# A change to a kernel

A Trainium2 kernel in Tile. Each change is traced through the code before it is run; then its result is given, and at the end why.

## The inputs

From the reference program:

~~~python
D_MODEL = 1024
BATCH = 1
SEQ = 256
DEPTH = 1
N_MEM = 256
EPS = 1e-6
MIX_WIDTH = D_MODEL
M_HEADS = 4
M_WIDTH = MIX_WIDTH // 2
M_DV = M_WIDTH // M_HEADS
M_DK = M_DV // 2
CONV_K = 4
CHUNK = 64
F_BIAS_LO = 3.0
F_BIAS_HI = 6.0
A_HEADS = 4
A_DV = 128
A_WIDTH = A_HEADS * A_DV
Q_LORA = 256
KV_LORA = 128
NOPE_DIM = 128
ROPE_DIM = 64
A_QK = NOPE_DIM + ROPE_DIM
ROPE_THETA = 10000.0
Q_BLOCK = 128
IN_SPLITS = (M_WIDTH, M_WIDTH, M_WIDTH, M_HEADS, M_HEADS, Q_LORA, KV_LORA, ROPE_DIM)
IN_COLS = sum(IN_SPLITS)
X_HEADS = 4
X_HD = 128
X_WIDTH = X_HEADS * X_HD
D_FF = 4 * D_MODEL
N_META = 16
ATT_HEADS = 8
ATT_KV_HEADS = 2
ATT_HEAD_DIM = 64
WINDOW = 128
WINDOW_CHUNKS = WINDOW // CHUNK
GLA_HEADS = 4
GLA_DK = 64
GLA_DV = 128
GLA_GATE_RANK = 16
GLA_GATE_TEMP = 16.0
D_FF_2 = 2816
ATT_Q = ATT_HEADS * ATT_HEAD_DIM
ATT_KV = ATT_KV_HEADS * ATT_HEAD_DIM
GLA_QK = GLA_HEADS * GLA_DK
GLA_V = GLA_HEADS * GLA_DV
_drawn_inputs = setup_inputs
def setup_inputs(seed=0):
    out = dict(first_inputs(seed))
    for name, value in second_inputs(seed + 1).items():
        if name != "x":
            out[name + "_2"] = value
    return out
def setup_inputs(seed=0):
    import zlib
    import numpy as np
    out = dict(_drawn_inputs(seed))
    spreads = {}
    factors = {'conv_b': 5.226,
     'b_igate': 64.0,
     'm_out_g': 7.969,
     'cq_norm_g': 5.137,
     'ckv_norm_g': 3.007,
     'qk_norm_q': 4.508,
     'qk_norm_k': 5.397,
     'a_out_g': 4.573,
     'norm_x_g': 8.0,
     'norm_mem_g': 8.0,
     'xq_norm_g': 8.0,
     'xk_norm_g': 8.0,
     'norm_ffn_g': 3.607,
     'ffn1_norm_2': 8.0,
     'mix_norm_2': 7.394,
     'gla_gate_b_2': 6.749,
     'gla_out_norm_2': 29.878,
     'att_sinks_2': 8.0,
     'ffn2_norm_2': 33.053}
    for name, (base, spread) in spreads.items():
        noise = np.random.default_rng([zlib.crc32(name.encode()), seed]).standard_normal(out[name].shape)
        drawn = base * np.exp(spread * noise) if base else spread * noise
        out[name] = __import__('jax').numpy.asarray(drawn.astype(out[name].dtype))
    for name, factor in factors.items():
        out[name] = (out[name] * factor).astype(out[name].dtype)
    return out
~~~

## The kernel

This version passes the check below. Parts that the changes do not touch are left out, as marked.

~~~python
import math
from contextlib import ExitStack
import numpy as np
import concourse.bass as bass
import concourse.tile as tile
from concourse import mybir
from concourse._compat import with_exitstack
F32 = mybir.dt.float32
F32R = mybir.dt.float32r
BF16 = mybir.dt.bfloat16
I32 = mybir.dt.int32
AF = mybir.ActivationFunctionType
ALU = mybir.AluOpType
AX = mybir.AxisListType
P = 128
D = 1024
KD = D // P
T = 256
NM = 16
TM = T + NM
EPS = 1e-6
FF1 = 4096 // P
FF2 = 2816 // P
NEG = -1.0e30
HALF = 8
GROUP = 16
WARM = 11
LAST = 2
ROPE_INV = [float(1.0 / (10000.0 ** (i / 32.0))) for i in range(32)]
def _schedule():
    out = []
    def fm(name, nk, cols, rows=None):
        for k in range(nk):
            out.append((name, rows[k] if rows else k, cols, 1))
    def tm(name, nk, c0, n=512):
        for k in range(nk):
            out.append((name, k, [(c0, n, 0)], n // P))
    def col(c0):
        return [(c0, P, 0)]
    for k in range(KD):
        out.append(("w_in", k, [(1544, 384, 0), (1928, 64, 384), (1536, 8, 448)], 4))
    for m in range(4):
        fm("w_in", KD, col(m * P))
    tm("w_in", KD, 512)
    for k in range(2):
        out.append(("w_uq", k, [(h * 192, P, h * P) for h in range(4)], 4))
    for k in range(2):
        out.append(("w_uq", k, [(h * 192 + 128, 64, h * 64) for h in range(4)], 2))
# ... lines 49 to 98 left out
SCHED = _schedule()
NTILES = sum(b[3] for b in SCHED)
def _groups():
    sizes = [4, 4, 8, 8, 8]
    left = NTILES - sum(sizes)
    while left > 0:
        sizes.append(min(GROUP, left))
        left -= sizes[-1]
    return sizes
GROUPS = _groups()
_PARAMS = [
# ... lines 110 to 115 left out
def _columns(parts):
    at, n = {}, 0
    for name, w in parts:
        at[name] = (n, w)
        n += w
    return at, n
ROWCOL, NROW = _columns([("gq", 64), ("gk", 64), ("inv", 32)])
C2COL, NC2 = _columns([("reset", 2 * TM), ("gmask", P)])
B1COL, NB1 = _columns([("identb", P), ("causal", P)])
PCOL, NPAR = _columns(_PARAMS)
B2COL, NB2 = _columns([("slopes", 8 * P), ("dist0", NM + P), ("dist1", TM)])
@with_exitstack
def two_block_kernel(
    ctx: ExitStack,
    tc: tile.TileContext,
    x_t: bass.AP,
    mem_t: bass.AP,
    meta_t: bass.AP,
    pos: bass.AP,
    params: bass.AP,
    ident_c: bass.AP,
    rowpar: bass.AP,
    consts2: bass.AP,
    bconsts1: bass.AP,
    bconsts2: bass.AP,
    wqk_m: bass.AP,
    gate_w: bass.AP,
    final_g: bass.AP,
    wstream: bass.AP,
    out: bass.AP,
):
    nc = tc.nc
    V, S, G, PE = nc.vector, nc.scalar, nc.gpsimd, nc.tensor
    cpool = ctx.enter_context(tc.tile_pool(name="cpool", bufs=1))
    wraw = ctx.enter_context(tc.tile_pool(name="wraw", bufs=3))
    wsplit = ctx.enter_context(tc.tile_pool(name="wsplit", bufs=3))
    res = ctx.enter_context(tc.tile_pool(name="res", bufs=2))
    act = ctx.enter_context(tc.tile_pool(name="act", bufs=2))
    tmp = ctx.enter_context(tc.tile_pool(name="tmp", bufs=2))
    ps_l = ctx.enter_context(tc.tile_pool(name="ps_l", bufs=4, space=bass.MemoryType.PSUM))
    ps_a = ctx.enter_context(tc.tile_pool(name="ps_a", bufs=4, space=bass.MemoryType.PSUM))
    def lin():
        return ps_l.tile([P, 512], F32, tag="lin", name="lin")
    def aux():
        return ps_a.tile([P, 512], F32, tag="aux", name="aux")
    def f512(tag="f512", bufs=8):
        return tmp.tile([P, 512], F32, tag=tag, name=tag, bufs=bufs)
    def f256():
        return tmp.tile([P, TM], F32, tag="f256", name="f256", bufs=8)
    xT = res.tile([P, KD, TM], F32, tag="res", name="xT")
    par = cpool.tile([P, NPAR], F32, name="par")
    nc.sync.dma_start(out=xT[:, 0:2, 0:T], in_=x_t[:, 0:2, :])
    nc.sync.dma_start(out=par, in_=params)
    def pc(name, i=0, n=1):
        c0, _ = PCOL[name]
        return par[:, c0 + i:c0 + i + n]
    def load(pool, src, dt, name):
        t = pool.tile([P, src.shape[1]], dt, name=name)
        nc.sync.dma_start(out=t, in_=src)
        return t
    def part(t, cols, name):
        c0, w = cols[name]
        return t[:, c0:c0 + w]
    ones = cpool.tile([P, P], F32, name="ones")
    V.memset(ones, 1.0)
    halfpi = cpool.tile([P, 1], F32, name="halfpi")
    V.memset(halfpi, math.pi / 2)
    warm = cpool.tile([P, 1], F32, name="warm")
    S.activation(warm, ones[:, 0:1], AF.Exp)
    class Stream:
        def __init__(self):
            self.pending, self.chunks = [], []
            self.g = self.off = self.at = self.end = 0
        def load(self):
            if self.g >= len(GROUPS):
                return False
            n = GROUPS[self.g]
            t = wraw.tile([P, GROUP * P], F32, tag="raw", name="raw")
            nc.sync.dma_start(
                out=t[:, 0:n * P],
                in_=wstream[self.off:self.off + n * P * P].rearrange("(p c) -> p c", p=P),
            )
            for i in range(0, n, HALF):
                self.pending.append((t, i, min(HALF, n - i)))
            self.g += 1
            self.off += n * P * P
            return True
        def convert(self):
            while len(self.pending) < 4 and self.load():
                pass
            t, i, n = self.pending.pop(0)
            hi = wsplit.tile([P, HALF * P], F32R, tag="whi", name="whi")
            lo = wsplit.tile([P, HALF * P], F32R, tag="wlo", name="wlo")
            raw = t[:, i * P:(i + n) * P]
            S.copy(hi[:, 0:n * P], raw)
            V.tensor_sub(lo[:, 0:n * P], raw, hi[:, 0:n * P].bitcast(F32))
            self.chunks.append((self.end, hi, lo))
            self.end += n
        def get(self, w=1):
            while self.end < min(self.at + w + 2 * HALF, NTILES):
                self.convert()
            while len(self.chunks) > 1 and self.chunks[1][0] <= self.at:
                self.chunks.pop(0)
            s, hi, lo = self.chunks[0]
            c = slice((self.at - s) * P, (self.at - s + w) * P)
            self.at += w
            return hi[:, c], lo[:, c]
    W = Stream()
    def mm(o, a, b, start, stop, **kw):
        PE.matmul(o, a, b, start=start, stop=stop, **kw)
    ps = aux()
    for i in range(WARM):
        mm(ps[:, 0:P], ones, ones, True, True)
    def fm(ps, hi, lo, nk, t0=0, n=T):
        for k in range(nk):
            wh, wl = W.get()
            xh, xl = hi[:, k, t0:t0 + n], lo[:, k, t0:t0 + n]
            mm(ps, wh, xh, k == 0, False)
            mm(ps, wh, xl, False, False)
            mm(ps, wl, xh, False, k == nk - 1)
    def tmk(ps, xh, xl, wh, wl, start, stop):
        mm(ps, xh, wh, start, False)
        mm(ps, xh, wl, False, False)
        mm(ps, xl, wh, False, stop)
    def tm2(pss, hi, lo, nk, n=512):
        for k in range(nk):
            wh, wl = W.get(4)
            for i in range(2):
                t = slice(i * P, (i + 1) * P)
                tmk(pss[i][:, 0:n], hi[:, k, t], lo[:, k, t], wh[:, 0:n], wl[:, 0:n], k == 0, k == nk - 1)
    def split(hi, lo, src, g):
        S.activation(hi, src, AF.Copy, scale=g)
        V.scalar_tensor_tensor(lo, src, g, hi.bitcast(F32), ALU.mult, ALU.subtract)
    al = 0.375 ** 0.2
    be = (0.375 * al) ** 0.2
    seed = 1597463007.0 + math.log2(be) * 2.0 ** 23
    def rsqrt(y, v):
        w = v.shape[1]
        s = tmp.tile([P, 3, 32], F32, tag="rsq", name="rsq", bufs=4)
        a, b, u = (s[:, i, 0:w] for i in range(3))
        V.tensor_scalar(a.bitcast(I32), v.bitcast(I32), -0.5, seed, ALU.mult, ALU.add)
        for c, o in ((be, a), (al, y)):
            V.tensor_mul(b, a, a)
            V.tensor_mul(u, b, v)
            V.scalar_tensor_tensor(b, u, -10.0 / 3.0 * c * c, u, ALU.add, ALU.mult)
            V.scalar_tensor_tensor(o, b, 5.0 * c ** 4, a, ALU.add, ALU.mult)
    def rstd_cols(y, ss, n):
        v = tmp.tile([P, 16], F32, tag="rsv", name="rsv", bufs=4)[:, 0:ss.shape[1]]
        V.tensor_scalar(v, ss, 1.0 / n, EPS, ALU.mult, ALU.add)
        rsqrt(y, v)
    def rows(ps, cols):
        w = ps.shape[1]
        for i in range(0, w, P):
            n = min(P, w - i)
            c = i // P
            PE.transpose(ps[:, i:i + n], cols[0:n, c:c + 1].to_broadcast([n, P]), ident[0:n, 0:n])
    class RowNorm:
        def __init__(self, n):
            self.n, self.acc = n, None
        def add(self, src):
            sq = f256()[:, 0:self.n]
            S.activation(sq, src, AF.Square)
            if self.acc is not None:
                V.tensor_add(sq, self.acc, sq)
            self.acc = sq
        def done(self):
            n = self.n
            nt = (n + P - 1) // P
            ps = aux()
            if n % P:
                V.memset(ps[:, 0:nt], 1.0)
            for i in range(nt):
                w = min(P, n - i * P)
                mm(ps[0:w, i:i + 1], self.acc[:, i * P:i * P + w], ones[:, 0:1], True, True)
            c = tmp.tile([P, 3], F32, tag="rc", name="rc", bufs=3)[:, 0:nt]
            rstd_cols(c, ps[:, 0:nt], D)
            return c
    def row_tile(c, n):
        rb = tmp.tile([P, TM], F32, tag="rb", name="rb")[:, 0:n]
        ps = aux()
        rows(ps[:, 0:n], c)
        S.copy(rb, ps[:, 0:n])
        return rb
    def token_rstd(src, c):
        sq = []
        for k in range(0, KD, 2):
            q = f512()
            S.activation(q.rearrange("p (a t) -> p a t", a=2), src[:, k:k + 2], AF.Square)
            sq.append(q)
        V.tensor_add(sq[0], sq[0], sq[1])
        V.tensor_add(sq[2], sq[2], sq[3])
        V.tensor_add(sq[0], sq[0], sq[2])
        ps = aux()
        for i in range(2):
            for a in range(2):
                mm(ps[:, i:i + 1], sq[0][:, a * T + i * P:a * T + (i + 1) * P], ones[:, 0:1], a == 0, a == 1)
        rstd_cols(c, ps[:, 0:2], D)
    def act_pair(n):
        a = act.tile([P, KD, TM], F32R, tag="ah", name="ah")
        b = act.tile([P, KD, TM], F32R, tag="al", name="al")
        return a[:, :, 0:n], b[:, :, 0:n]
    def flat(t):
        return t.rearrange("p a t -> p (a t)")
    def pipeline(items):
        items, active = list(items), []
        while items or active:
            if items:
                active.append(items.pop(0))
            for g in list(active):
                if next(g, False) is False:
                    active.remove(g)
    def bc(ap, n):
        return ap.unsqueeze(1).to_broadcast([ap.shape[0], n, ap.shape[1]])
# ... lines 329 to 333 left out
    ident = cpool.tile([P, P], F32, name="ident")
    nc.sync.dma_start(out=ident, in_=ident_c)
    hi, lo = act_pair(T)
    pss = [lin(), lin()]
    nl = 456
    rbc = cpool.tile([P, 2], F32, name="rbc")
# ... lines 340 to 343 left out
        wh, wl = W.get(4)
# ... lines 345 to 347 left out
    rb = row_tile(rbc, T)
    xst = ExitStack()
    xp = xst.enter_context(tc.tile_pool(name="xp", bufs=1))
    kx = xp.tile([P, 4, T], F32, name="kx")
    mix = ExitStack()
    mp = mix.enter_context(tc.tile_pool(name="mp", bufs=1))
    mt = mix.enter_context(tc.tile_pool(name="mt", bufs=2))
# ... lines 355 to 357 left out
    posi = mp.tile([P, 2], I32, name="posi")
    nc.sync.dma_start(out=posi, in_=pos)
    wqk = mp.tile([P, 4, P], F32, name="wqk")
    nc.sync.dma_start(out=wqk, in_=wqk_m)
    def head_sums(o, z):
        a = z.shape[1]
        sq = f512()[:, 0:a * T]
        S.activation(sq.rearrange("p (a t) -> p a t", a=a), z, AF.Square)
        for i in range(2 * a):
            mm(o[:, i:i + 1], sq[:, i * P:(i + 1) * P], ones[:, 0:1], True, True)
    def head_squares(o, src):
        sq = f512()
        S.activation(sq, src, AF.Square)
        V.tensor_reduce(o, sq.rearrange("p (a e) -> p a e", a=o.shape[1]), AX.X, ALU.add)
    def to_heads(dst, src, r, g):
        z = f512()
        V.tensor_tensor(z.rearrange("p (h e) -> p h e", h=4), src.rearrange("p (h e) -> p h e", h=4),
                        r.unsqueeze(2).to_broadcast([P, 4, P]), ALU.mult)
        ps = aux()
        for h in range(4):
            PE.transpose(ps[:, h * P:(h + 1) * P], z[:, h * P:(h + 1) * P], ident)
        S.activation(dst, ps.rearrange("p (h t) -> p h t", h=4), AF.Copy, scale=g)
    seg = ((0, 256), (256, 128), (384, 64))
    rl = mp.tile([P, 2, 3], F32, name="rl")
    ssl = mp.tile([P, 2, 3], F32, name="ssl")
    for i in range(2):
        sq = f512()[:, 0:448]
        S.activation(sq, pss[i][:, 0:448], AF.Square)
        for m, (c0, n) in enumerate(seg):
            V.tensor_reduce(ssl[:, i, m:m + 1], sq[:, c0:c0 + n], AX.X, ALU.add)
    r2 = mp.tile([P, 2], F32, name="r2")
    V.tensor_mul(r2, rbc, rbc)
    for m, (c0, n) in enumerate(seg):
        V.scalar_tensor_tensor(ssl[:, :, m], ssl[:, :, m], 1.0 / n, r2, ALU.mult, ALU.mult)
    V.tensor_scalar(flat(ssl), flat(ssl), EPS, None, ALU.add)
    rsqrt(flat(rl), flat(ssl))
    V.tensor_tensor(rl, rl, rbc.unsqueeze(2).to_broadcast([P, 2, 3]), ALU.mult)
    lath = mp.tile([P, 3, T], F32R, tag="sh0", name="lath")
    latl = mp.tile([P, 3, T], F32R, tag="sh1", name="latl")
    gt = mp.tile([P, 2, 8], F32, name="gt")
    krz = mp.tile([P, 2, 64], F32, name="krz")
# ... lines 399 to 410 left out
    def rstd_after(y, ss, n, r, g=1.0):
        a = ss.shape[1]
        v = tmp.tile([P, 16], F32, tag="rav", name="rav").rearrange("p (a i) -> p a i", i=2)[:, 0:a]
        r2 = tmp.tile([P, 2], F32, tag="ra2", name="ra2")
        V.tensor_mul(r2, r, r)
        V.scalar_tensor_tensor(v, ss, 1.0 / n, bc(r2, a), ALU.mult, ALU.mult)
        V.tensor_scalar(v, v, EPS, None, ALU.add)
        rsqrt(flat(y), flat(v))
        V.scalar_tensor_tensor(y, y, g, bc(r, a), ALU.mult, ALU.mult)
    bi, bf = pc("b_gates", 0)[0:4], pc("b_gates", 1)[0:4]
    ga = mp.tile([4, T], F32, name="ga")
    gb = f256()[0:4, 0:T]
    rowB = mp.tile([4, T], F32, name="rowB")
    rowZ = mp.tile([4, T], F32, name="rowZ")
    rowM = mp.tile([4, T], F32, name="rowM")
    rowm = ga
    ps = aux()
# ... lines 428 to 431 left out
    S.activation(ga, gf, AF.Abs, bias=bf)
    S.activation(ga, ga, AF.Exp, scale=-1.0)
    S.activation(ga, ga, AF.Ln, bias=ones[0:4, 0:1])
# ... lines 435 to 440 left out
    ps = aux()
# ... lines 442 to 444 left out
    zc = mp.tile([P, 4, 4], F32, name="zc")
    em = mp.tile([P, 2, 4], F32, name="em")
    V.tensor_copy(flat(zc), ps[:, 0:16])
    S.activation(flat(em), ps[:, 16:24], AF.Exp, scale=-1.0)
    dT = mp.tile([P, 4, 384], F32, name="dT")
    for h in range(4):
        ps = aux()
# ... lines 452 to 457 left out
    qm = mp.tile([P, 2, T], F32, name="qm")
    km = mp.tile([P, 2, T], F32, name="km")
    ubuf = res.tile([P, KD, TM], F32, tag="res", name="ubuf")
# ... lines 461 to 463 left out
        ps = lin()
# ... lines 465 to 471 left out
        S.activation(th, y, AF.Tanh, scale=0.5)
# ... lines 473 to 480 left out
    posf = mp.tile([P, 2], F32, name="posf")
    trig = mp.tile([P, 4, 2, 32], F32, name="trig")
# ... lines 483 to 498 left out
    S.activation(cosT, kk, AF.Sin, scale=-1.0, bias=halfpi)
    rope_cos, rope_sin = {}, {}
    for name in ("gq", "gk"):
        g = part(rowp, ROWCOL, name)
        tc_ = rope_cos[name] = mp.tile([P, 2, 64], F32, name="cos" + name)
        ts_ = rope_sin[name] = mp.tile([P, 2, 64], F32, name="sin" + name)
# ... lines 505 to 508 left out
    def rope(z, name, n):
        a = f512()[:, 0:128 * n].rearrange("p (i h d) -> p i h d", i=2, h=n)
        b = f512()[:, 0:128 * n].rearrange("p (i h d) -> p i h d", i=2, h=n)
        V.tensor_tensor(a, z, rope_cos[name].unsqueeze(2).to_broadcast([P, 2, n, 64]), ALU.mult)
        for o in (0, 32):
            V.tensor_tensor(b[:, :, :, o:o + 32], z[:, :, :, 32 - o:64 - o],
                            rope_sin[name][:, :, o:o + 32].unsqueeze(2).to_broadcast([P, 2, n, 32]), ALU.mult)
        return a, b
    v1 = mp.tile([P, 2, 4, P + 1], F32, name="v1")
    G.memset(v1[:, :, :, P:P + 1], 1.0)
    pss = [lin(), lin()]
# ... lines 520 to 522 left out
    hm = mp.tile([P, 2, 4, P], F32, name="hm")
    ssm = mp.tile([P, 2, 4], F32, name="ssm")
    def mlstm_head(h):
        j, p0 = h // 2, 64 * (h % 2)
        ps = aux()
# ... lines 528 to 537 left out
        dn = mt.tile([P, 2, 1], F32, tag="dn", name="dn")
# ... lines 539 to 546 left out
    kr = mp.tile([P, T], F32, name="kr")
# ... lines 548 to 550 left out
    ps = aux()
# ... lines 552 to 554 left out
    qn = mp.tile([P, 4, T], F32, name="qn")
    kn = mp.tile([P, 4, T], F32, name="kn")
    qr = mp.tile([P, 2, T], F32, name="qr")
    sh = mp.tile([P, 24], F32, name="sh")
    rh = mp.tile([P, 24], F32, name="rh")
    psq = [lin(), lin()]
    tm2(psq, lath, latl, 2)
    for i in range(2):
        head_squares(sh[:, 4 * i:4 * i + 4], psq[i])
    psr = aux()
    wr = [W.get(2) for _ in range(2)]
    for i in range(2):
        t = slice(i * P, (i + 1) * P)
        for k in range(2):
            tmk(psr[:, i * T:(i + 1) * T], lath[:, k, t], latl[:, k, t], *wr[k], k == 0, k == 1)
    head_squares(sh[:, 8:16], psr)
    V.tensor_scalar(sh[:, 0:8], sh[:, 0:8], 1.0 / 128, EPS, ALU.mult, ALU.add)
    V.tensor_scalar(sh[:, 8:16], sh[:, 8:16], 1.0 / 64, EPS, ALU.mult, ALU.add)
    rsqrt(rh[:, 0:16], sh[:, 0:16])
    psk = [lin(), aux()]
    tm2(psk, lath[:, 2:3], latl[:, 2:3], 1)
    for i in range(2):
        head_squares(sh[:, 16 + 4 * i:20 + 4 * i], psk[i])
    V.tensor_scalar(sh[:, 16:24], sh[:, 16:24], 1.0 / 128, EPS, ALU.mult, ALU.add)
    rsqrt(rh[:, 16:24], sh[:, 16:24])
    for i in range(2):
        to_heads(qn[:, :, i * P:(i + 1) * P], psq[i], rh[:, 4 * i:4 * i + 4], pc("qk_q_nope"))
# ... lines 582 to 586 left out
    ps = aux()
    for j in range(2):
        for i in range(2):
            PE.transpose(ps[:, j * T + i * P:j * T + (i + 1) * P],
                         a[:, i, 2 * j:2 * j + 2].rearrange("p h d -> p (h d)"), ident)
    S.copy(flat(qr), ps)
    for i in range(2):
        to_heads(kn[:, :, i * P:(i + 1) * P], psk[i], rh[:, 16 + 4 * i:20 + 4 * i], pc("qk_k_nope"))
    va = mp.tile([P, 2, 512], F32, name="va")
    pss = [lin(), lin()]
    tm2(pss, lath[:, 2:3], latl[:, 2:3], 1)
    for i in range(2):
        S.copy(va[:, i], pss[i])
    memT = res.tile([P, KD, TM], F32, tag="res", name="memT")
    nc.sync.dma_start(out=memT[:, :, 0:T], in_=mem_t)
    mh, ml = xp.tile([P, KD, T], F32R, name="mh"), xp.tile([P, KD, T], F32R, name="ml")
    for k in range(KD):
        split(mh[:, k], ml[:, k], memT[:, k, 0:T], pc("norm_mem_g", k))
    oa = mp.tile([P, 2, 4, P], F32, tag="sh0", name="oa")
    ss = mp.tile([P, 2, 4], F32, name="ss")
    asc = 192.0 ** -0.5
    def latent_head(h):
        j, p0 = h // 2, 64 * (h % 2)
        ps = aux()
# ... lines 611 to 616 left out
        mx = mt.tile([P, 2], F32, tag="mx", name="mx")
# ... lines 618 to 621 left out
        sm = mt.tile([P, 2, 1], F32, tag="sm", name="sm")
# ... lines 623 to 641 left out
    rbh = mp.tile([P, 2], F32, name="rbh")
    V.tensor_scalar(rbh, rbc, 0.5, None, ALU.mult)
    og = mp.tile([P, 2, 512], F32, name="og")
    pss = [lin(), lin()]
# ... lines 646 to 650 left out
    rm = mp.tile([P, 2, 4], F32, name="rm")
    rstd_cols(flat(rm), flat(ssm), 128)
    mg = mp.tile([P, 4], F32, name="mg")
    V.tensor_scalar(mg, pc("m_out_g", 0, 4), 0.5, None, ALU.mult)
    for h in range(4):
        pt = aux()
        for i in range(2):
            V.scalar_tensor_tensor(hm[:, i, h], hm[:, i, h], rm[:, i, h:h + 1],
                                   og[:, i, h * P:(h + 1) * P], ALU.mult, ALU.mult)
            PE.transpose(pt[:, i * P:(i + 1) * P], hm[:, i, h], ident)
        split(yh[:, h], yl[:, h], pt[:, 0:T], mg[:, h:h + 1])
    ra = mp.tile([P, 2, 4], F32, name="ra")
    rstd_cols(flat(ra), flat(ss), 128)
    for h in range(4):
        pt = aux()
        for i in range(2):
            V.tensor_scalar(oa[:, i, h], oa[:, i, h], ra[:, i, h:h + 1], None, ALU.mult)
            PE.transpose(pt[:, i * P:(i + 1) * P], oa[:, i, h], ident)
        split(yh[:, 4 + h], yl[:, 4 + h], pt[:, 0:T], pc("a_out_g", h))
    rmc = xp.tile([P, 2], F32, name="rmc")
    token_rstd(memT[:, :, 0:T], rmc)
    pss = [lin(), lin()]
    tm2(pss, mh, ml, KD)
    sk = mp.tile([P, 2, 4], F32, name="sk")
    rk = mp.tile([P, 2, 4], F32, name="rk")
    rm2 = mp.tile([P, 2], F32, name="rm2")
    V.tensor_mul(rm2, rmc, rmc)
    for i in range(2):
        head_squares(sk[:, i], pss[i])
    V.scalar_tensor_tensor(sk, sk, 1.0 / 128, rm2.unsqueeze(2).to_broadcast([P, 2, 4]), ALU.mult, ALU.mult)
    V.tensor_scalar(flat(sk), flat(sk), EPS, None, ALU.add)
    rsqrt(flat(rk), flat(sk))
    V.tensor_tensor(rk, rk, rmc.unsqueeze(2).to_broadcast([P, 2, 4]), ALU.mult)
    for i in range(2):
        to_heads(kx[:, :, i * P:(i + 1) * P], pss[i], rk[:, i], pc("xk_norm_g"))
    def feed(src, m, hi, lo, g, nrm, n):
        split(hi[:, m, 0:n], lo[:, m, 0:n], src, g)
        nrm.add(src)
    x1T = res.tile([P, KD, TM], F32, tag="res", name="x1T")
    hi, lo = act_pair(T)
    nrm = RowNorm(T)
    for m in range(KD):
        ps = lin()
        fm(ps[:, 0:T], yh, yl, KD)
        V.tensor_add(x1T[:, m, 0:T], ps[:, 0:T], xT[:, m, 0:T])
        feed(x1T[:, m, 0:T], m, hi, lo, pc("norm_x_g", m), nrm, T)
    rbc = nrm.done()
    mix.close()
    mix = ExitStack()
    mp = mix.enter_context(tc.tile_pool(name="cp", bufs=1))
    mt = mix.enter_context(tc.tile_pool(name="ct", bufs=2))
    qx = mp.tile([P, 4, T], F32, name="qx")
    xsc = 128.0 ** -0.5
    qs = mp.tile([P, 4, 2], F32, name="qs")
    sums = aux()
    for j in range(2):
        ps = lin()
        for i in range(2):
            fm(ps[:, i * T:(i + 1) * T], hi, lo, KD)
        S.activation(flat(qx[:, 2 * j:2 * j + 2]), ps, AF.Copy, scale=pc("xq_norm_g"))
        head_sums(sums[:, 4 * j:4 * j + 4], ps.rearrange("p (a t) -> p a t", a=2))
    rstd_after(qs, sums[:, 0:8].rearrange("p (a i) -> p a i", i=2), 128, rbc, xsc)
    vx = mp.tile([P, 2, 512], F32, name="vx")
    oh = mp.tile([P, 4, T], F32R, name="oh")
    ol = mp.tile([P, 4, T], F32R, name="ol")
    pts = {}
    def cross_head(h):
        ps = aux()
        for i in range(2):
            mm(ps[:, i * T:(i + 1) * T], qx[:, h, i * P:(i + 1) * P], kx[:, h], True, True)
        mx = mt.tile([P, 2], F32, tag="mx", name="mx")
# ... lines 722 to 724 left out
        sm = mt.tile([P, 2], F32, tag="smx", name="smx")
        for i in range(2):
            S.activation(pr[:, i], ps[:, i * T:(i + 1) * T], AF.Exp, bias=mx[:, i:i + 1],
                         scale=qs[:, h, i:i + 1], accum_out=sm[:, i:i + 1])
        V.reciprocal(sm, sm)
        for i in range(2):
# ... lines 731 to 737 left out
    pipeline(cross_head(h) for h in range(4))
    pss = [lin(), lin()]
    tm2(pss, mh, ml, KD)
    for i in range(2):
        V.tensor_scalar(vx[:, i], pss[i], rmc[:, i:i + 1], None, ALU.mult)
    for h in range(4):
        po = aux()
        for b in range(2):
            mm(po[:, 0:T], vx[:, b, h * P:(h + 1) * P], pts[h][:, b], b == 0, b == 1)
        S.copy(oh[:, h], po[:, 0:T])
        V.tensor_sub(ol[:, h], po[:, 0:T], oh[:, h].bitcast(F32))
    x2T = res.tile([P, KD, TM], F32, tag="res", name="x2T")
    hi, lo = act_pair(T)
    nrm = RowNorm(T)
    for m in range(KD):
        ps = lin()
        fm(ps[:, 0:T], oh, ol, 4)
        V.tensor_add(x2T[:, m, 0:T], ps[:, 0:T], x1T[:, m, 0:T])
        feed(x2T[:, m, 0:T], m, hi, lo, pc("norm_ffn_g", m), nrm, T)
    rb = row_tile(nrm.done(), T)
    mix.close()
    xst.close()
    hT = res.tile([P, KD, TM], F32, tag="res", name="hT")
    nc.scalar.dma_start(out=hT[:, :, 0:NM], in_=meta_t)
    ff = ExitStack()
    fp = ff.enter_context(tc.tile_pool(name="fp1", bufs=1))
    fh = fp.tile([P, FF1, T], F32R, name="fh")
    fl = fp.tile([P, FF1, T], F32R, name="fl")
    for m in range(FF1):
        ps = lin()
        fm(ps[:, 0:T], hi, lo, KD)
        t = f256()
        V.scalar_tensor_tensor(t[:, 0:T], ps[:, 0:T], 0.0, rb, ALU.max, ALU.mult)
        p = f256()
        S.activation(p[:, 0:T], t[:, 0:T], AF.Square)
        S.copy(fh[:, m], p[:, 0:T])
        V.tensor_sub(fl[:, m], p[:, 0:T], fh[:, m].bitcast(F32))
    hi, lo = act_pair(TM)
    nrm = RowNorm(TM)
    for m in range(KD):
        ps = lin()
        fm(ps[:, 0:T], fh, fl, FF1)
        V.tensor_add(hT[:, m, NM:TM], ps[:, 0:T], x2T[:, m, 0:T])
        feed(hT[:, m], m, hi, lo, pc("ffn1_norm_2", m), nrm, TM)
    rb = row_tile(nrm.done(), TM)
    ff.close()
    def swiglu_tile(hi, lo, rb, n, fh, fl, m):
        pg, pu = lin(), lin()
        fm(pg[:, 0:n], hi, lo, KD, 0, n)
        fm(pu[:, 0:n], hi, lo, KD, 0, n)
        zg = f256()
        zu = f256()
        th = f256()
        zg, zu, th = zg[:, 0:n], zu[:, 0:n], th[:, 0:n]
        V.tensor_mul(zg, pg[:, 0:n], rb)
        S.activation(th, zg, AF.Tanh, scale=0.5)
        V.tensor_mul(zu, pu[:, 0:n], rb)
        V.scalar_tensor_tensor(th, th, 1.0, zg, ALU.add, ALU.mult)
        V.tensor_mul(zu, th, zu)
        S.copy(fh[:, m, 0:n], zu)
        V.tensor_sub(fl[:, m, 0:n], zu, fh[:, m, 0:n].bitcast(F32))
    ff = ExitStack()
    fp = ff.enter_context(tc.tile_pool(name="fp2", bufs=1))
    fh = fp.tile([P, FF2, TM], F32R, name="gh")
    fl = fp.tile([P, FF2, TM], F32R, name="gl")
    for m in range(FF2):
        swiglu_tile(hi, lo, rb, TM, fh, fl, m)
    h1T = res.tile([P, KD, TM], F32, tag="res", name="h1T")
    hi, lo = act_pair(TM)
    nrm = RowNorm(TM)
    for m in range(KD):
        ps = lin()
        fm(ps[:, 0:TM], fh, fl, FF2, 0, TM)
        V.scalar_tensor_tensor(h1T[:, m], ps[:, 0:TM], 0.25, hT[:, m], ALU.mult, ALU.add)
        feed(h1T[:, m], m, hi, lo, pc("mix_norm_2", m), nrm, TM)
    rb = row_tile(nrm.done(), TM)
    ff.close()
    mix = ExitStack()
    mp = mix.enter_context(tc.tile_pool(name="np", bufs=1))
    mt = mix.enter_context(tc.tile_pool(name="nt", bufs=2))
    rf = rb[:, NM:TM]
    c2t = load(mp, consts2, F32, "c2t")
    b2t = load(mp, bconsts2, BF16, "b2t")
    reset, gmask = (part(c2t, C2COL, n) for n in ("reset", "gmask"))
    slopes, dist0, dist1 = (part(b2t, B2COL, n) for n in ("slopes", "dist0", "dist1"))
    gw = mp.tile([16, T], F32, name="gw")
    nc.scalar.dma_start(out=gw, in_=gate_w)
    def proj_all(dst):
        ps = lin()
        fm(ps[:, 0:TM], hi, lo, KD, 0, TM)
        V.tensor_mul(dst, ps[0:dst.shape[0], 0:TM], rb[0:dst.shape[0]])
    def proj_frames(dst):
        ps = lin()
        fm(ps[:, 0:T], hi, lo, KD, NM, T)
        V.tensor_mul(dst, ps[:, 0:T], rf)
    gl = mp.tile([16, TM], F32, name="glow")
    proj_all(gl)
    zt = mp.tile([P, 2, TM], F32, name="zt")
    za = mp.tile([P, 2, TM], F32, name="za")
    for b in range(2):
        ps = aux()
        mm(ps[:, 0:TM], gw[:, b * P:(b + 1) * P], gl, True, True)
        S.activation(zt[:, b], ps[:, 0:TM], AF.Identity, bias=pc("gla_gate_b_2", b))
    S.activation(flat(za), flat(zt), AF.Abs)
    S.activation(flat(za), flat(za), AF.Exp, scale=-1.0)
    S.activation(flat(za), flat(za), AF.Ln, bias=ones[:, 0:1])
    V.scalar_tensor_tensor(flat(za), flat(zt), 0.0, flat(za), ALU.min, ALU.subtract)
    cb = mp.tile([P, 2, TM], F32, name="cb")
    V.tensor_tensor_scan(flat(cb), reset, flat(za), 0.0, ALU.mult, ALU.add)
    it = 1.0 / 16.0
    eb = mp.tile([P, 2, T], F32, name="eb")
    en = mp.tile([P, 2, T], F32, name="en")
    ed = mp.tile([P, 2, 208], F32, name="ed")
    bl = mp.tile([P, 2, 4], F32, name="bl")
    dec = mp.tile([P, 2, 4], F32, name="dec")
    last = cb[:, :, 15:15 + 64 * 3 + 1:64]
    V.tensor_scalar(bl, last, it, None, ALU.mult)
    S.activation(dec, bl, AF.Exp)
    S.activation(eb, cb[:, :, NM:TM], AF.Exp, scale=it)
    S.activation(en, cb[:, :, NM:TM], AF.Exp, scale=-it)
    for b in range(2):
        for c in range(4):
            c0, c1_ = (0, 16) if c == 0 else (16 + 64 * (c - 1), 16 + 64 * c)
            S.activation(ed[:, b, c0:c1_], cb[:, b, c0:c1_], AF.Exp, scale=-it, bias=bl[:, b, c:c + 1])
    gk = mp.tile([P, 2, TM], F32, name="gk")
    ke = mp.tile([P, 2, T], F32, name="ke")
    kd = mp.tile([P, 2, 208], F32, name="kd")
    for b in range(2):
        proj_all(gk[:, b])
        V.tensor_mul(kd[:, b], gk[:, b, 0:208], ed[:, b])
        V.tensor_mul(ke[:, b], gk[:, b, NM:TM], en[:, b])
    qe = mp.tile([P, 2, T], F32, name="qe")
    for b in range(2):
        z = f256()[:, 0:T]
        proj_frames(z)
        V.scalar_tensor_tensor(qe[:, b], z, 0.125, eb[:, b], ALU.mult, ALU.mult)
    kdt = mp.tile([P, 2, 2, P], F32, name="kdt")
    kdm = mp.tile([NM, 2, P], F32, name="kdm")
    for b in range(2):
        ps = aux()
        PE.transpose(ps[:, 0:P], kd[:, b, NM:NM + P], ident)
        PE.transpose(ps[0:64, P:2 * P], kd[:, b, NM + P:208], ident)
        PE.transpose(ps[0:NM, 2 * P:3 * P], kd[:, b, 0:NM], ident)
        S.copy(kdt[:, b, 0], ps[:, 0:P])
        S.copy(kdt[0:64, b, 1], ps[0:64, P:2 * P])
        V.tensor_copy(kdm[:, b], ps[0:NM, 2 * P:3 * P])
    vf = mp.tile([P, 2, 4, P], F32, name="vf")
    vm = mp.tile([NM, 4, P], F32, name="vm")
    pss = [aux(), aux(), aux()]
    for h in range(4):
        gv = f256()
        proj_all(gv)
        for i in range(2):
            PE.transpose(pss[i][:, h * P:(h + 1) * P], gv[:, NM + i * P:NM + (i + 1) * P], ident)
        PE.transpose(pss[2][0:NM, h * P:(h + 1) * P], gv[:, 0:NM], ident)
    for i in range(2):
        S.copy(vf[:, i].rearrange("p h e -> p (h e)"), pss[i])
    V.tensor_copy(vm.rearrange("p h e -> p (h e)"), pss[2][0:NM])
    ak = mp.tile([P, TM], F32, name="ak")
    proj_all(ak)
    aq = mp.tile([P, 4, T], F32, name="aq")
    for j in range(4):
        proj_frames(aq[:, j])
    av = f256()
    proj_all(av)
    avb = mp.tile([P, 4, P], F32, name="avb")
    G.memset(avb[64:P, 1], 0.0)
    ps = aux()
    for i, c0 in enumerate((0, 80, 144)):
        PE.transpose(ps[:, i * P:(i + 1) * P], av[:, c0:c0 + P], ident)
    V.tensor_copy(avb[0:80, 0], ps[0:80, 0:P])
    V.tensor_copy(avb[0:64, 1], ps[0:64, P:2 * P])
# ... lines 910 to 912 left out
    st = mp.tile([P, 4, 2, P], F32, name="st")
    for c in range(4):
        ps = aux()
# ... lines 916 to 931 left out
    ogl = mp.tile([P, 2, 2, 2, P], F32, name="ogl")
    ssg = mp.tile([P, 2, 2, 2, 1], F32, name="ssg")
    for i in range(2):
        pss = [aux(), aux()]
# ... lines 936 to 939 left out
        at = f512().rearrange("p (b h t) -> p b h t", b=2, h=2)
# ... lines 941 to 955 left out
    rg = mp.tile([P, 2, 2, 2, 1], F32, name="rg")
# ... lines 957 to 960 left out
    sk8 = mp.tile([P, 8], F32, name="sk8")
# ... lines 962 to 964 left out
    def window_head(j, i):
        h, p0 = j + 4 * i, 64 * i
        ps = aux()
# ... lines 968 to 973 left out
        mx = mt.tile([P, 2], F32, tag="mx", name="mx")
# ... lines 975 to 978 left out
        sm = mt.tile([P, 2], F32, tag="smw", name="smw")
        se = mt.tile([P, 2], F32, tag="sew", name="sew")
        S.activation(pr[:, 0:n0], r0, AF.Exp, bias=mx[:, 0:1], scale=0.125, accum_out=sm[:, 0:1])
        S.activation(pr[:, n0:], r1, AF.Exp, bias=mx[:, 1:2], scale=0.125, accum_out=sm[:, 1:2])
        S.activation(se, mx, AF.Exp, bias=pc("att_sinks_2", h))
# ... lines 984 to 988 left out
        cols = (0, n0, 80, n0 + NM + P, n0 + 80)
# ... lines 990 to 1008 left out
    sgr = mp.tile([P, 4, T], F32, name="sgr")
    for h in range(4):
        t = mt.tile([P, T], F32, tag="gt", name="gt")
# ... lines 1012 to 1014 left out
    gates = mp.tile([P, 2 * KD, T], F32, name="gates")
# ... lines 1016 to 1018 left out
    gon = mp.tile([P, 1], F32, name="gon")
# ... lines 1020 to 1029 left out
    for m in range(KD):
        pa, pb = lin(), lin()
        fm(pa[:, 0:T], brh[:, 0:4], brl[:, 0:4], 4)
        fm(pb[:, 0:T], brh[:, 4:8], brl[:, 4:8], 4)
        ya = f256()[:, 0:T]
        yb = f256()[:, 0:T]
        V.scalar_tensor_tensor(ya, gates[:, m], 1.0, pa[:, 0:T], ALU.add, ALU.mult)
        V.scalar_tensor_tensor(yb, gates[:, KD + m], 1.0, pb[:, 0:T], ALU.add, ALU.mult)
        V.tensor_add(ya, ya, yb)
        S.copy(mxh[:, m, 0:T], ya)
        V.tensor_sub(mxl[:, m, 0:T], ya, mxh[:, m, 0:T].bitcast(F32))
    h2T = res.tile([P, KD, TM], F32, tag="res", name="h2T")
    hi, lo = act_pair(T)
    nrm = RowNorm(T)
    for m in range(KD):
        ps = lin()
        fm(ps[:, 0:T], mxh, mxl, KD)
        V.scalar_tensor_tensor(h2T[:, m, 0:T], ps[:, 0:T], 0.5, h1T[:, m, NM:TM], ALU.mult, ALU.add)
        feed(h2T[:, m, 0:T], m, hi, lo, pc("ffn2_norm_2", m), nrm, T)
    rb = row_tile(nrm.done(), T)
    mix.close()
    ff = ExitStack()
    fp = ff.enter_context(tc.tile_pool(name="fp3", bufs=1))
    fh = fp.tile([P, FF2, T], F32R, name="eh")
    fl = fp.tile([P, FF2, T], F32R, name="el")
    h2 = fp.tile([P, 2, D], F32, name="h2")
    fg = load(fp, final_g, F32, "fg")
    for i in range(2):
        for a in range(2):
            ps = aux()
            for m in range(4):
                PE.transpose(ps[:, m * P:(m + 1) * P], h2T[:, 4 * a + m, i * P:(i + 1) * P], ident)
            S.copy(h2[:, i, 512 * a:512 * a + 512], ps)
    for m in range(FF2):
        swiglu_tile(hi, lo, rb, T, fh, fl, m)
    pss = [[aux(), aux()], [aux(), aux()]]
    def down(k, i, a, w):
        t = slice(i * P, (i + 1) * P)
        tmk(pss[i][a], fh[:, k, t], fl[:, k, t], *w, k == 0, k == FF2 - 1)
    for k in range(FF2 - LAST):
        for a in range(2):
# ... lines 1071 to 1074 left out
    ssf = fp.tile([P, 2, 2], F32, name="ssf")
    rs = fp.tile([P, 2, 2], F32, name="rs")
    rf2 = fp.tile([P, 2], F32, name="rf2")
# ... lines 1078 to 1091 left out
        S.activation(y, y, AF.Copy, scale=rf2[:, i:i + 1])
# ... lines 1093 to 1096 left out
def _consts():
    c2 = np.zeros((P, NC2), np.float32)
    b1, b2 = np.zeros((P, NB1), np.float32), np.zeros((P, NB2), np.float32)
    def put(a, cols, name, v):
        c0, w = cols[name]
        a[0:v.shape[0], c0:c0 + w] = v
# ... lines 1103 to 1127 left out
    at, g, off, room = 0, 0, 0, GROUPS[0]
    view = stream[0:room * P * P].reshape(P, room * P)
    for name, k, cols, wd in SCHED:
        src = w[name][k * P:(k + 1) * P]
# ... lines 1132 to 1145 left out
    def put(name, v):
        c0, n = PCOL[name]
        par[:, c0:c0 + n] = v
# ... lines 1149 to 1163 left out
    def fmaj(a):
        return np.ascontiguousarray(a.T.reshape(KD, P, -1).transpose(1, 0, 2))
# ... lines 1166 to 1183 left out
_INS = ["x_t", "mem_t", "meta_t", "pos", "params", "ident_c", "rowpar", "consts2", "bconsts1", "bconsts2", "wqk_m", "gate_w", "final_g",
        "wstream"]
_OUTS = [((T, D), "float32")]
def kernel(**inputs):
# ... lines 1188 to 1192 left out
    for name in _INS:
        a = laid[name]
        arrays[f"in_{name}_dram"] = a
        args.append(nc.dram_tensor(f"in_{name}_dram", a.shape, mybir.dt.from_np(a.dtype), kind="ExternalInput").ap())
    for i, (shape, dtype) in enumerate(_OUTS):
        dt = mybir.dt.from_np(np.dtype(dtype))
        args.append(nc.dram_tensor(f"out_{i}_dram", shape, dt, kind="ExternalOutput").ap())
# ... lines 1200 to 1204 left out
~~~

## The check

Each version is built for the chip and then run in the instruction-level simulator with its race detector on. The run must end, and the outputs must be finite and agree with the reference within bounds. A version can fail by a data race, a semaphore race, a deadlock, NaN or inf, wrong values, a read of memory that it has not written, or a refusal by the build. The simulator fills memory that was never written with NaN and refuses most reads of bytes that still belong to an earlier tile. Tile gives a tile its slot at its first write; tiles of one tag take their slots in the order in which the code first writes them, while other ready work may be reordered; a deadlock over slots is found when the kernel is built.

## Change 1, to the kernel above

~~~diff
--- before.py
+++ after.py
@@ -152,8 +152,8 @@
     res = ctx.enter_context(tc.tile_pool(name="res", bufs=2))
     act = ctx.enter_context(tc.tile_pool(name="act", bufs=2))
     tmp = ctx.enter_context(tc.tile_pool(name="tmp", bufs=2))
-    ps_l = ctx.enter_context(tc.tile_pool(name="ps_l", bufs=4, space=bass.MemoryType.PSUM))
-    ps_a = ctx.enter_context(tc.tile_pool(name="ps_a", bufs=4, space=bass.MemoryType.PSUM))
+    ps_l = ctx.enter_context(tc.tile_pool(name="ps_l", bufs=5, space=bass.MemoryType.PSUM))
+    ps_a = ctx.enter_context(tc.tile_pool(name="ps_a", bufs=3, space=bass.MemoryType.PSUM))
     def lin():
         return ps_l.tile([P, 512], F32, tag="lin", name="lin")
     def aux():
@@ -231,8 +231,8 @@
             wh, wl = W.get()
             xh, xl = hi[:, k, t0:t0 + n], lo[:, k, t0:t0 + n]
             mm(ps, wh, xh, k == 0, False)
-            mm(ps, wh, xl, False, False)
-            mm(ps, wl, xh, False, k == nk - 1)
+            mm(ps, wl, xh, False, False)
+            mm(ps, wh, xl, False, k == nk - 1)
     def tmk(ps, xh, xl, wh, wl, start, stop):
         mm(ps, xh, wh, start, False)
         mm(ps, xh, wl, False, False)
@@ -271,14 +271,20 @@
             PE.transpose(ps[:, i:i + n], cols[0:n, c:c + 1].to_broadcast([n, P]), ident[0:n, 0:n])
     class RowNorm:
         def __init__(self, n):
-            self.n, self.acc = n, None
+            self.n, self.acc, self.c, self.rb = n, None, None, None
         def add(self, src):
             sq = f256()[:, 0:self.n]
             S.activation(sq, src, AF.Square)
             if self.acc is not None:
                 V.tensor_add(sq, self.acc, sq)
             self.acc = sq
-        def done(self):
+        def row(self):
+            if self.rb is None:
+                self.rb = row_tile(self.cols(), self.n)
+            return self.rb
+        def cols(self):
+            if self.c is not None:
+                return self.c
             n = self.n
             nt = (n + P - 1) // P
             ps = aux()
@@ -287,9 +293,9 @@
             for i in range(nt):
                 w = min(P, n - i * P)
                 mm(ps[0:w, i:i + 1], self.acc[:, i * P:i * P + w], ones[:, 0:1], True, True)
-            c = tmp.tile([P, 3], F32, tag="rc", name="rc", bufs=3)[:, 0:nt]
-            rstd_cols(c, ps[:, 0:nt], D)
-            return c
+            self.c = tmp.tile([P, 3], F32, tag="rc", name="rc", bufs=3)[:, 0:nt]
+            rstd_cols(self.c, ps[:, 0:nt], D)
+            return self.c
     def row_tile(c, n):
         rb = tmp.tile([P, TM], F32, tag="rb", name="rb")[:, 0:n]
         ps = aux()
@@ -369,6 +375,9 @@
         sq = f512()
         S.activation(sq, src, AF.Square)
         V.tensor_reduce(o, sq.rearrange("p (a e) -> p a e", a=o.shape[1]), AX.X, ALU.add)
+    def head_accum(o, src):
+        for h in range(4):
+            S.activation(f256()[:, 0:P], src[:, h * P:(h + 1) * P], AF.Square, accum_out=o[:, h:h + 1])
     def to_heads(dst, src, r, g):
         z = f512()
         V.tensor_tensor(z.rearrange("p (h e) -> p h e", h=4), src.rearrange("p (h e) -> p h e", h=4),
@@ -574,7 +583,7 @@
     psk = [lin(), aux()]
     tm2(psk, lath[:, 2:3], latl[:, 2:3], 1)
     for i in range(2):
-        head_squares(sh[:, 16 + 4 * i:20 + 4 * i], psk[i])
+        head_accum(sh[:, 16 + 4 * i:20 + 4 * i], psk[i])
     V.tensor_scalar(sh[:, 16:24], sh[:, 16:24], 1.0 / 128, EPS, ALU.mult, ALU.add)
     rsqrt(rh[:, 16:24], sh[:, 16:24])
     for i in range(2):
@@ -676,7 +685,7 @@
     rm2 = mp.tile([P, 2], F32, name="rm2")
     V.tensor_mul(rm2, rmc, rmc)
     for i in range(2):
-        head_squares(sk[:, i], pss[i])
+        head_accum(sk[:, i], pss[i])
     V.scalar_tensor_tensor(sk, sk, 1.0 / 128, rm2.unsqueeze(2).to_broadcast([P, 2, 4]), ALU.mult, ALU.mult)
     V.tensor_scalar(flat(sk), flat(sk), EPS, None, ALU.add)
     rsqrt(flat(rk), flat(sk))
@@ -694,7 +703,6 @@
         fm(ps[:, 0:T], yh, yl, KD)
         V.tensor_add(x1T[:, m, 0:T], ps[:, 0:T], xT[:, m, 0:T])
         feed(x1T[:, m, 0:T], m, hi, lo, pc("norm_x_g", m), nrm, T)
-    rbc = nrm.done()
     mix.close()
     mix = ExitStack()
     mp = mix.enter_context(tc.tile_pool(name="cp", bufs=1))
@@ -707,6 +715,7 @@
         ps = lin()
         for i in range(2):
             fm(ps[:, i * T:(i + 1) * T], hi, lo, KD)
+            rbc = nrm.cols()
         S.activation(flat(qx[:, 2 * j:2 * j + 2]), ps, AF.Copy, scale=pc("xq_norm_g"))
         head_sums(sums[:, 4 * j:4 * j + 4], ps.rearrange("p (a t) -> p a t", a=2))
     rstd_after(qs, sums[:, 0:8].rearrange("p (a i) -> p a i", i=2), 128, rbc, xsc)
@@ -754,7 +763,6 @@
         fm(ps[:, 0:T], oh, ol, 4)
         V.tensor_add(x2T[:, m, 0:T], ps[:, 0:T], x1T[:, m, 0:T])
         feed(x2T[:, m, 0:T], m, hi, lo, pc("norm_ffn_g", m), nrm, T)
-    rb = row_tile(nrm.done(), T)
     mix.close()
     xst.close()
     hT = res.tile([P, KD, TM], F32, tag="res", name="hT")
@@ -763,15 +771,30 @@
     fp = ff.enter_context(tc.tile_pool(name="fp1", bufs=1))
     fh = fp.tile([P, FF1, T], F32R, name="fh")
     fl = fp.tile([P, FF1, T], F32R, name="fl")
-    for m in range(FF1):
-        ps = lin()
-        fm(ps[:, 0:T], hi, lo, KD)
+    def relu_squared(m, ps, rb):
         t = f256()
         V.scalar_tensor_tensor(t[:, 0:T], ps[:, 0:T], 0.0, rb, ALU.max, ALU.mult)
         p = f256()
         S.activation(p[:, 0:T], t[:, 0:T], AF.Square)
         S.copy(fh[:, m], p[:, 0:T])
         V.tensor_sub(fl[:, m], p[:, 0:T], fh[:, m].bitcast(F32))
+    def late(n, project, finish):
+        first = None
+        for m in range(n):
+            r = project(m)
+            if m == 0:
+                nrm.cols()
+                first = r
+            else:
+                rb = nrm.row()
+                if m == 1:
+                    finish(0, first, rb)
+                finish(m, r, rb)
+    def project_t(m):
+        ps = lin()
+        fm(ps[:, 0:T], hi, lo, KD)
+        return ps
+    late(FF1, project_t, relu_squared)
     hi, lo = act_pair(TM)
     nrm = RowNorm(TM)
     for m in range(KD):
@@ -779,12 +802,13 @@
         fm(ps[:, 0:T], fh, fl, FF1)
         V.tensor_add(hT[:, m, NM:TM], ps[:, 0:T], x2T[:, m, 0:T])
         feed(hT[:, m], m, hi, lo, pc("ffn1_norm_2", m), nrm, TM)
-    rb = row_tile(nrm.done(), TM)
     ff.close()
-    def swiglu_tile(hi, lo, rb, n, fh, fl, m):
+    def swiglu_tile(hi, lo, nrm, n, fh, fl, m):
         pg, pu = lin(), lin()
         fm(pg[:, 0:n], hi, lo, KD, 0, n)
+        nrm.cols()
         fm(pu[:, 0:n], hi, lo, KD, 0, n)
+        rb = nrm.row()
         zg = f256()
         zu = f256()
         th = f256()
@@ -801,7 +825,7 @@
     fh = fp.tile([P, FF2, TM], F32R, name="gh")
     fl = fp.tile([P, FF2, TM], F32R, name="gl")
     for m in range(FF2):
-        swiglu_tile(hi, lo, rb, TM, fh, fl, m)
+        swiglu_tile(hi, lo, nrm, TM, fh, fl, m)
     h1T = res.tile([P, KD, TM], F32, tag="res", name="h1T")
     hi, lo = act_pair(TM)
     nrm = RowNorm(TM)
@@ -810,28 +834,31 @@
         fm(ps[:, 0:TM], fh, fl, FF2, 0, TM)
         V.scalar_tensor_tensor(h1T[:, m], ps[:, 0:TM], 0.25, hT[:, m], ALU.mult, ALU.add)
         feed(h1T[:, m], m, hi, lo, pc("mix_norm_2", m), nrm, TM)
-    rb = row_tile(nrm.done(), TM)
     ff.close()
     mix = ExitStack()
     mp = mix.enter_context(tc.tile_pool(name="np", bufs=1))
     mt = mix.enter_context(tc.tile_pool(name="nt", bufs=2))
-    rf = rb[:, NM:TM]
     c2t = load(mp, consts2, F32, "c2t")
     b2t = load(mp, bconsts2, BF16, "b2t")
     reset, gmask = (part(c2t, C2COL, n) for n in ("reset", "gmask"))
     slopes, dist0, dist1 = (part(b2t, B2COL, n) for n in ("slopes", "dist0", "dist1"))
     gw = mp.tile([16, T], F32, name="gw")
     nc.scalar.dma_start(out=gw, in_=gate_w)
+    def product(n=TM):
+        ps = lin()
+        fm(ps[:, 0:n], hi, lo, KD, TM - n, n)
+        return ps
     def proj_all(dst):
-        ps = lin()
-        fm(ps[:, 0:TM], hi, lo, KD, 0, TM)
-        V.tensor_mul(dst, ps[0:dst.shape[0], 0:TM], rb[0:dst.shape[0]])
+        V.tensor_mul(dst, product()[:, 0:TM], nrm.row())
     def proj_frames(dst):
-        ps = lin()
-        fm(ps[:, 0:T], hi, lo, KD, NM, T)
-        V.tensor_mul(dst, ps[:, 0:T], rf)
+        V.tensor_mul(dst, product(T)[:, 0:T], nrm.row()[:, NM:TM])
+    pgl = product()
+    nrm.cols()
+    pgk = [product()]
+    rb = nrm.row()
+    pgk.append(product())
     gl = mp.tile([16, TM], F32, name="glow")
-    proj_all(gl)
+    V.tensor_mul(gl, pgl[0:16, 0:TM], rb[0:16])
     zt = mp.tile([P, 2, TM], F32, name="zt")
     za = mp.tile([P, 2, TM], F32, name="za")
     for b in range(2):
@@ -863,7 +890,7 @@
     ke = mp.tile([P, 2, T], F32, name="ke")
     kd = mp.tile([P, 2, 208], F32, name="kd")
     for b in range(2):
-        proj_all(gk[:, b])
+        V.tensor_mul(gk[:, b], pgk[b][:, 0:TM], rb)
         V.tensor_mul(kd[:, b], gk[:, b, 0:208], ed[:, b])
         V.tensor_mul(ke[:, b], gk[:, b, NM:TM], en[:, b])
     qe = mp.tile([P, 2, T], F32, name="qe")
@@ -1046,7 +1073,6 @@
         fm(ps[:, 0:T], mxh, mxl, KD)
         V.scalar_tensor_tensor(h2T[:, m, 0:T], ps[:, 0:T], 0.5, h1T[:, m, NM:TM], ALU.mult, ALU.add)
         feed(h2T[:, m, 0:T], m, hi, lo, pc("ffn2_norm_2", m), nrm, T)
-    rb = row_tile(nrm.done(), T)
     mix.close()
     ff = ExitStack()
     fp = ff.enter_context(tc.tile_pool(name="fp3", bufs=1))
@@ -1061,7 +1087,7 @@
                 PE.transpose(ps[:, m * P:(m + 1) * P], h2T[:, 4 * a + m, i * P:(i + 1) * P], ident)
             S.copy(h2[:, i, 512 * a:512 * a + 512], ps)
     for m in range(FF2):
-        swiglu_tile(hi, lo, rb, T, fh, fl, m)
+        swiglu_tile(hi, lo, nrm, T, fh, fl, m)
     pss = [[aux(), aux()], [aux(), aux()]]
     def down(k, i, a, w):
         t = slice(i * P, (i + 1) * P)
~~~

### Trace

**Step 1. The hunks, in order.**
- Pools: `ps_l` goes from 4 to 5 bufs and `ps_a` from 4 to 3. Tag "lin" now has five 2 KiB slots, tag "aux" three.
- `fm`: the second and third matmul of each k swap places.
- `RowNorm`: `done()` becomes cached `cols()` and `row()`, touching an aux tile and tags "rc" and "rb".
- `head_accum`: new, four Square activations with `accum_out` into `f256()` scratch. It replaces `head_squares` for `psk` and for the xk `pss`.
- Cross block: `rbc = nrm.cols()` moves after the first `fm` of each j.
- FFN1: `relu_squared`, `late` and `project_t` defer the row scale, so tile 0's finish comes after tile 1's project.
- `swiglu_tile` takes `nrm`, with `cols()` after the gate product and `row()` after the up product.
- GLA: `product`, `proj_all`, `proj_frames`, `pgl` and `pgk`. `rf` and the old `rb` are removed.
- End: the second `swiglu_tile` call passes `nrm`.

**Step 2. PSUM space.** One `[P, 512]` F32 tile is 2048 bytes, which is one bank. 5 + 3 = 8 banks, and the Trainium skill's PSUM page gives 8 per partition. The total fits.

**Step 3. `fm` order.** For k = 0, `wh*xh` has start True. The next two matmuls accumulate, and the last, at k = nk-1, carries stop. The same three products enter the sum, so only rounding order differs. In the cross block, two `fm` calls share a bank in column halves. The second start clears the bank's bits, not its data, and the first group is already finished by then in PE program order. The inserted `cols()` writes a different aux tile, so neither group is disturbed.

**Step 4. `RowNorm` caching.** Does a name get read before it exists? `row_tile` is defined later in the same function body, and `row()` is called only afterwards. `cols()` writes `self.c` through `rstd_cols` before returning it. Each stage makes a new `RowNorm`, so the cache is never stale. `late` reads the outer `nrm`, and `late(FF1, ...)` runs before `nrm = RowNorm(TM)`. The sum held in `self.acc` is an "f256" tile (8 bufs). In `late`, m = 0 calls `nrm.cols()` before `relu_squared` takes any f256; in swiglu, `cols()` precedes `zg = f256()`. The accumulator is read before its slot can be needed again.

**Step 5. `late` by hand.** m = 0: `r` is the first lin tile, and `cols()` runs. m = 1: a second lin tile, `row()`, finish 0, finish 1. m = 2 and m = 31: finish straight away. At most two lin tiles are open out of five, and the `rb` shape `[P, 256]` matches `t[:, 0:T]`.

**Step 6. GLA projections.** The weight order was gl, gk0, gk1; now it is `pgl`, `pgk[0]`, `pgk[1]`, which is the same. Three lin tiles are open, with five slots. `product(T)` starts at `TM - n` = 16 = NM, as before. `proj_all` now uses the whole `nrm.row()`, and its remaining destinations (`gv`, `ak`, `av`) have 128 partitions; the 16-row `gl` uses `rb[0:16]`. Whether the omitted lines 1012-1018 name `rf` cannot be seen.

**Step 7. `head_accum`.** ScalarE reads PSUM at `src[:, h*128:(h+1)*128]`, writes SBUF scratch and puts a `[P, 1]` sum into its own column of `sh` or `sk`. i = 0, 1 with h = 0..3 fills columns 16..23 of `sh` and all eight of `sk`. The ScalarE activation-tables page gives the accumulator as the fp32 sum along the free dim, so the values match the reduce they replace.

**Step 8. Three aux slots where several are held at once.** `pss = [aux(), aux(), aux()]` for `vf`: three open tiles, and the loop between them uses only lin through `proj_all`. Exactly three fit, and the copies release them. In the cross block the `cols()` tile is read, in code order, before `sums` is first written, so the two need not be open together. `psk` holds one aux tile while `to_heads` takes others in turn. `mlstm_head`, `latent_head`, `cross_head` and `window_head` are partly left out, so their demand is not counted.

**Step 9. The last down projection.** `pss = [[aux(), aux()], [aux(), aux()]]` is unchanged and asks for four aux tiles. `down` runs `tmk(pss[i][a], ..., k == 0, k == FF2 - 1)` with FF2 = 22. The loop printed is `for k in range(FF2 - LAST)` outside `for a in range(2)`. Each of the four tiles therefore opens at k = 0 and gets its stop matmul at k = 21. Tiles (0,0), (1,0) and one tile of a = 1 take the three slots. The fourth tile's first write needs a slot that one of the others gives up only after its k = 21 matmul and its evacuation.

**Step 10. Can reordering free a slot first?** Suppose the open tiles' matmuls for k = 1, 2, ... run ahead of the fourth tile's k = 0 matmul. They need weights through `W.get(4)`. Each k uses two gets of four blocks, eight blocks, and `wsplit` has three slots of HALF = 8 blocks for each of "whi" and "wlo": 24 blocks, about three k steps. The full contraction is 22 * 8 = 176 blocks. The chunk holding the k = 0, a = 1 weights cannot be released until the fourth tile has read it. Chunk tiles of one tag are first written in code order, and each later chunk also holds a = 1 weights that the fourth tile must read, so the stream halts after about three k steps, far before k = 21. The cycle closes: fourth tile waits for an aux slot, the slot waits for k = 21, k = 21 waits for a weight chunk, the chunk's slot waits for the fourth tile's k = 0 read. Of the omitted lines 1071-1074 the first three sit inside the k and a loops, and none can give a tile its k = 21 term at k = 0.

**Step 11. Before the fix of four tiles, an outside release?** The aux tiles before this point are the h2 transposes, copied by `S.copy(h2...)`, and the norm tiles, each read at once. They give their slots back, but that only yields three.

**Step 12. Weighing.** The rewritten norms, projections and sums close on the printed lines. The aux shortage at the four-tile accumulation holds under every schedule and should show as a slot deadlock when the kernel is built. An unseen use of `rf`, or an earlier shortage in a partly hidden head, is only possible. The forecast is a deadlock.

Verdict before the run: it deadlocks (chance of passing: 3 in 100).

### Result

The version deadlocked.

~~~text
DeadlockException: Deadlock detected!
Tile aux_10442 (needed by I-10456, InstMatmult from kernel.py::225) is waiting for a slot of tag 'aux' (without tag= or offset=, a tile's tag is its name) of pool 'ps_a' (bufs=3); all of that tag's slots are held by aux_10439, aux_10440, aux_10441.
Tile whi_10467 (needed by I-10469, InstTensorCopy from kernel.py::210) is waiting for a slot of tag 'whi' (without tag= or offset=, a tile's tag is its name) of pool 'wsplit' (bufs=3); all of that tag's slots are held by whi_10383, whi_10413, whi_10449.
Tile raw_10499 (needed by I-10500, InstDMACopy from kernel.py::194) is waiting for a slot of tag 'raw' (without tag= or offset=, a tile's tag is its name) of pool 'wraw' (bufs=3); all of that tag's slots are held by raw_10341, raw_10411, raw_10465.
If the tiles on a line above must be live at the same time, raise bufs= for their tag or give some of them another tag.
  line 1226, in kernel: with tile.TileContext(nc) as tc:
~~~

## Trying a fix

Step 9 found it: `aux_10442` is the fourth down accumulator, and `aux_10439` to `aux_10441` hold all three slots of `ps_a`; the `whi` and `raw` lines are step 10's stalled stream. The fourth accumulator needs another bank, and tag "lin" has five.

~~~diff
--- before.py
+++ after.py
@@ -1089,5 +1089,5 @@
     for m in range(FF2):
         swiglu_tile(hi, lo, nrm, T, fh, fl, m)
-    pss = [[aux(), aux()], [aux(), aux()]]
+    pss = [[aux(), aux()], [aux(), lin()]]
     def down(k, i, a, w):
         t = slice(i * P, (i + 1) * P)
~~~

Three accumulators take the three aux slots and the fourth takes a lin slot once an earlier `swiglu_tile` product has been read, so all four can open at k = 0 and the weight chunks drain. Both tags give the same shape, and the 5 + 3 banks stay. The risk is a left-out epilogue line that wants more slots, or a race or wrong value that the build error hid; the printed norms and sums give no sign of one. Chance of passing: 91 in 100.

The patched version passed the check.

The run confirms the cure for the check; the version was not run on a chip. The patch keeps five "lin" and three "aux" slots and gives the fourth accumulator a "lin" slot, which stays taken until that sum is evacuated. Four "aux" slots would do too, but eight banks would then leave "lin" four. That the left-out epilogue reads `pss[1][1]` equally well from "lin" rested on unseen lines; the pass bears it out.

## Why change 1 failed

The check's description gives the rule that a tile takes its slot at its first write, and the message shows `aux_10442` waiting on a tag whose three slots are all held. `down` keeps each tile open from `k == 0` to `k == FF2 - 1`, so four live tiles need four slots. In the first passing kernel `bufs=4` on `ps_a` gave them; in the patched version three "aux" slots and one of "lin" do.

On a chip. The build stops while the instructions are being ordered, so no program exists and nothing reaches a chip.

On a chip. The build stops while the instructions are being ordered, so no program exists and nothing reaches a chip.

The trace in hindsight. The forecast was right. Step 9 decided it by counting four live accumulators against three slots, and step 10 closed the cycle; its 22 * 8 = 176 blocks and 3 * 8 = 24 blocks recount correctly.

False in step 1: "moves after the first `fm` of each j". `rbc = nrm.cols()` stands inside `for i in range(2)`, so it is called after each of the four `fm` calls and computes only at the first.

Step 9's order of the tiles, step 10's two gets for each k and its "sit inside the k and a loops" rest on left-out lines; the message itself shows the shortage of one slot and the stalled stream.

The patched version passed with `ps_a` at three, so the demand that step 8 left uncounted, in the partly hidden heads, fits in three aux slots. The pass also settles step 6's doubt about `rf`.

To carry over. When a change takes a slot from a tag, count at every use of that tag, untouched code included, the tiles that must be open together, each from its first write to its last use; here four accumulators over 22 steps met three slots.
